# Sink-softmax normalisation in the windowed attention, and a longer, more constrained search in the instruction-ordering pass

A Trainium2 kernel in Tile, reviewed for correctness before it was run.

## The reference

~~~python
import jax, jax.numpy as jnp
from jax import lax
import numpy as np
D_MODEL = 1024
BATCH = 1
SEQ = 2048
DEPTH = 1
DN_HEADS = 4
DN_HEAD_DIM = 128
DN_WIDTH = DN_HEADS * DN_HEAD_DIM
DN_CONV = 5
DN_CHUNK = 64
N_DIR = 2
SWA_Q_HEADS = 8
SWA_KV_HEADS = 2
SWA_HEAD_DIM = 64
SWA_WIDTH = SWA_Q_HEADS * SWA_HEAD_DIM
SWA_KV_WIDTH = SWA_KV_HEADS * SWA_HEAD_DIM
WINDOW = 128
BLOCK = 128
ROPE_THETA = 10000.0
EPS = 1e-6
MIX_WIDTH = DN_WIDTH + SWA_WIDTH
SPLITS = (DN_WIDTH, DN_WIDTH, DN_WIDTH, DN_WIDTH, N_DIR * DN_HEADS, N_DIR * DN_HEADS,
          SWA_WIDTH, SWA_KV_WIDTH, SWA_KV_WIDTH, SWA_WIDTH)
IN_WIDTH = 4 * DN_WIDTH + 2 * N_DIR * DN_HEADS + 2 * SWA_WIDTH + 2 * SWA_KV_WIDTH
kernel_name = 'hybrid_gdn_swa_parallel_heads'
def rms_norm(x, w):
    xf = x.astype(jnp.float32)
    y = xf * lax.rsqrt(jnp.mean(xf * xf, axis=-1, keepdims=True) + EPS)
    return (y * w.astype(jnp.float32)).astype(x.dtype)
def l2_norm(x):
    return x * lax.rsqrt(jnp.sum(x * x, axis=-1, keepdims=True) + EPS)
def rope_tables(seq, dim):
    inv_freq = ROPE_THETA ** (-jnp.arange(0, dim, 2, dtype=jnp.float32) / dim)
    ang = jnp.arange(seq, dtype=jnp.float32)[:, None] * inv_freq[None, :]
    ang = jnp.concatenate([ang, ang], axis=-1)
    return jnp.cos(ang), jnp.sin(ang)
def rotary(x, cos, sin):
    half = x.shape[-1] // 2
    rot = jnp.concatenate([-x[..., half:], x[..., :half]], axis=-1)
    return x * cos[:, None, :] + rot * sin[:, None, :]
def centred_depthwise_conv(x, w):
    pad = (w.shape[0] - 1) // 2
    return lax.conv_general_dilated(
        x, w[:, None, :].astype(x.dtype), window_strides=(1,), padding=[(pad, pad)],
        dimension_numbers=('NWC', 'WIO', 'NWC'), feature_group_count=x.shape[-1])
def gated_delta_rule_chunked(q, k, v, g, beta):
    b, t, h, dk = q.shape
    dv = v.shape[-1]
    c = DN_CHUNK
    n = t // c
    def to_chunks(a):
        return jnp.moveaxis(a.reshape(b, n, c, h, *a.shape[3:]), 3, 1)
    q, k, v, g, beta = (to_chunks(a) for a in (q, k, v, g, beta))
    g = jnp.cumsum(g, axis=-1)
    incl = jnp.tril(jnp.ones((c, c), dtype=bool))
    strict = jnp.tril(jnp.ones((c, c), dtype=bool), -1)
    decay = jnp.exp(jnp.where(incl, g[..., :, None] - g[..., None, :], -jnp.inf))
    k_beta = k * beta[..., None]
    m = jnp.where(strict, jnp.einsum('bhncd,bhnsd->bhncs', k_beta, k) * decay, 0.0)
    eye = jnp.eye(c, dtype=q.dtype)
    t_inv = lax.linalg.triangular_solve(eye + m, jnp.broadcast_to(eye, m.shape),
                                        left_side=True, lower=True, unit_diagonal=True)
    u = jnp.einsum('bhncs,bhnse->bhnce', t_inv, v * beta[..., None])
    w = jnp.einsum('bhncs,bhnsd->bhncd', t_inv, k_beta * jnp.exp(g)[..., None])
    a_intra = jnp.where(incl, jnp.einsum('bhncd,bhnsd->bhncs', q, k) * decay, 0.0)
    def step(state, inp):
        q_i, k_i, u_i, w_i, g_i, a_i = inp
        v_new = u_i - jnp.einsum('bhcd,bhde->bhce', w_i, state)
        o = (jnp.einsum('bhcd,bhde->bhce', q_i * jnp.exp(g_i)[..., None], state)
             + jnp.einsum('bhcs,bhse->bhce', a_i, v_new))
        g_last = g_i[..., -1]
        k_dec = k_i * jnp.exp(g_last[..., None] - g_i)[..., None]
        state = state * jnp.exp(g_last)[..., None, None] + jnp.einsum('bhcd,bhce->bhde', k_dec, v_new)
        return state, o
    xs = tuple(jnp.moveaxis(a, 2, 0) for a in (q, k, u, w, g, a_intra))
    state0 = jnp.zeros((b, h, dk, dv), dtype=q.dtype)
    _, o = lax.scan(step, state0, xs)
    o = jnp.moveaxis(o, 0, 2)
    return jnp.moveaxis(o, 1, 3).reshape(b, t, h, dv)
def gated_deltanet_bidir(q, k, v, beta_logit, decay_logit, conv_w, a_log, dt_bias):
    b, s, _ = q.shape
    qkv = jax.nn.silu(centred_depthwise_conv(jnp.concatenate([q, k, v], axis=-1), conv_w))
    q, k, v = jnp.split(qkv.astype(jnp.float32), 3, axis=-1)
    q = l2_norm(q.reshape(b, s, DN_HEADS, DN_HEAD_DIM)) * (DN_HEAD_DIM ** -0.5)
    k = l2_norm(k.reshape(b, s, DN_HEADS, DN_HEAD_DIM))
    v = v.reshape(b, s, DN_HEADS, DN_HEAD_DIM)
    beta = jax.nn.sigmoid(beta_logit.astype(jnp.float32).reshape(b, s, N_DIR, DN_HEADS))
    dl = decay_logit.astype(jnp.float32).reshape(b, s, N_DIR, DN_HEADS)
    g = -jnp.exp(a_log.astype(jnp.float32)) * jax.nn.softplus(dl + dt_bias.astype(jnp.float32))
    fwd = gated_delta_rule_chunked(q, k, v, g[:, :, 0], beta[:, :, 0])
    flip = lambda a: jnp.flip(a, axis=1)
    bwd = flip(gated_delta_rule_chunked(flip(q), flip(k), flip(v), flip(g[:, :, 1]), flip(beta[:, :, 1])))
    return fwd + bwd
def windowed_gqa_with_sinks(q, k, v, q_norm_w, k_norm_w, sinks):
    b, s, _ = q.shape
    nb = s // BLOCK
    nw = WINDOW // BLOCK
    span = BLOCK + 2 * WINDOW
    grp = SWA_Q_HEADS // SWA_KV_HEADS
    cos, sin = rope_tables(s, SWA_HEAD_DIM)
    q = rotary(rms_norm(q.astype(jnp.float32).reshape(b, s, SWA_Q_HEADS, SWA_HEAD_DIM), q_norm_w), cos, sin)
    k = rotary(rms_norm(k.astype(jnp.float32).reshape(b, s, SWA_KV_HEADS, SWA_HEAD_DIM), k_norm_w), cos, sin)
    v = v.astype(jnp.float32).reshape(b, s, SWA_KV_HEADS, SWA_HEAD_DIM)
    qb = q.reshape(b, nb, BLOCK, SWA_KV_HEADS, grp, SWA_HEAD_DIM)
    def band(a):
        ap = jnp.pad(a, ((0, 0), (WINDOW, WINDOW), (0, 0), (0, 0)))
        ab = ap.reshape(b, nb + 2 * nw, BLOCK, SWA_KV_HEADS, SWA_HEAD_DIM)
        return jnp.concatenate([ab[:, i:i + nb] for i in range(2 * nw + 1)], axis=2)
    kb, vb = band(k), band(v)
    scores = jnp.einsum('bnqhgd,bnkhd->bnhgqk', qb, kb) * (SWA_HEAD_DIM ** -0.5)
    q_pos = jnp.arange(nb)[:, None] * BLOCK + jnp.arange(BLOCK)[None, :]
    k_pos = jnp.arange(nb)[:, None] * BLOCK - WINDOW + jnp.arange(span)[None, :]
    rel = k_pos[:, None, :] - q_pos[:, :, None]
    valid = (jnp.abs(rel) <= WINDOW) & (k_pos[:, None, :] >= 0) & (k_pos[:, None, :] < s)
    scores = jnp.where(valid[None, :, None, None], scores, -jnp.inf)
    sink = sinks.astype(jnp.float32).reshape(SWA_KV_HEADS, grp)[None, None, :, :, None, None]
    mx = jnp.maximum(jnp.max(scores, axis=-1, keepdims=True), sink)
    p = jnp.exp(scores - mx)
    denom = jnp.sum(p, axis=-1, keepdims=True) + jnp.exp(sink - mx)
    out = jnp.einsum('bnhgqk,bnkhd->bnqhgd', p / denom, vb)
    return out.reshape(b, s, SWA_WIDTH)
def setup_inputs(seed: int = 0) -> dict:
    key = jax.random.key(seed)
    ks = jax.random.split(key, 12)
    x = jax.random.normal(ks[0], (BATCH, SEQ, D_MODEL), jnp.float32)
    norm_w = 1.0 + 0.02 * jax.random.normal(ks[1], (DEPTH, D_MODEL), jnp.float32)
    w_in = jax.random.normal(ks[2], (DEPTH, D_MODEL, IN_WIDTH), jnp.float32) * D_MODEL ** -0.5
    dn_conv_w = jax.random.normal(ks[3], (DEPTH, DN_CONV, 3 * DN_WIDTH), jnp.float32) * DN_CONV ** -0.5
    dn_a_log = jnp.log(jax.random.uniform(ks[4], (DEPTH, N_DIR, DN_HEADS), jnp.float32, 1.0, 16.0))
    dt = jnp.exp(jax.random.uniform(ks[5], (DEPTH, N_DIR, DN_HEADS), jnp.float32,
                                    float(np.log(1e-3)), float(np.log(1e-1))))
    dn_dt_bias = dt + jnp.log(-jnp.expm1(-dt))
    dn_out_norm_w = 1.0 + 0.02 * jax.random.normal(ks[6], (DEPTH, DN_HEAD_DIM), jnp.float32)
    swa_q_norm_w = 1.0 + 0.02 * jax.random.normal(ks[7], (DEPTH, SWA_HEAD_DIM), jnp.float32)
    swa_k_norm_w = 1.0 + 0.02 * jax.random.normal(ks[8], (DEPTH, SWA_HEAD_DIM), jnp.float32)
    swa_sinks = jax.random.normal(ks[9], (DEPTH, SWA_Q_HEADS), jnp.float32)
    w_out = jax.random.normal(ks[10], (DEPTH, MIX_WIDTH, D_MODEL), jnp.float32) * MIX_WIDTH ** -0.5
    return {'x': x, 'norm_w': norm_w, 'w_in': w_in, 'dn_conv_w': dn_conv_w, 'dn_a_log': dn_a_log,
            'dn_dt_bias': dn_dt_bias, 'dn_out_norm_w': dn_out_norm_w, 'swa_q_norm_w': swa_q_norm_w,
            'swa_k_norm_w': swa_k_norm_w, 'swa_sinks': swa_sinks, 'w_out': w_out}
def reference(x, norm_w, w_in, dn_conv_w, dn_a_log, dn_dt_bias, dn_out_norm_w,
              swa_q_norm_w, swa_k_norm_w, swa_sinks, w_out):
    b, s, _ = x.shape
    cuts = []
    acc = 0
    for width in SPLITS[:-1]:
        acc += width
        cuts.append(acc)
    for l in range(DEPTH):
        h = rms_norm(x, norm_w[l])
        proj = h @ w_in[l].astype(h.dtype)
        (dn_q, dn_k, dn_v, dn_z, dn_beta, dn_decay,
         sw_q, sw_k, sw_v, sw_z) = jnp.split(proj, cuts, axis=-1)
        dn = gated_deltanet_bidir(dn_q, dn_k, dn_v, dn_beta, dn_decay,
                                  dn_conv_w[l], dn_a_log[l], dn_dt_bias[l])
        dn = rms_norm(dn, dn_out_norm_w[l]).reshape(b, s, DN_WIDTH)
        dn = dn * jax.nn.silu(dn_z.astype(jnp.float32))
        sw = windowed_gqa_with_sinks(sw_q, sw_k, sw_v, swa_q_norm_w[l], swa_k_norm_w[l], swa_sinks[l])
        sw = sw * jax.nn.silu(sw_z.astype(jnp.float32))
        mix = jnp.concatenate([dn, sw], axis=-1).astype(x.dtype)
        x = x + mix @ w_out[l].astype(x.dtype)
    return x
_drawn_inputs = setup_inputs
def setup_inputs(seed=0):
    import zlib
    import numpy as np
    out = dict(_drawn_inputs(seed))
    spreads = {}
    factors = {'norm_w': 4.28,
     'dn_out_norm_w': 6.759,
     'swa_q_norm_w': 8.0,
     'swa_k_norm_w': 8.0,
     'swa_sinks': 8.0}
    for name, (base, spread) in spreads.items():
        noise = np.random.default_rng([zlib.crc32(name.encode()), seed]).standard_normal(out[name].shape)
        drawn = base * np.exp(spread * noise) if base else spread * noise
        out[name] = __import__('jax').numpy.asarray(drawn.astype(out[name].dtype))
    for name, factor in factors.items():
        out[name] = (out[name] * factor).astype(out[name].dtype)
    return out
~~~

## The kernel before

This version passed the check below.

Parts that the change does not touch are left out, as marked.

~~~python
import heapq
from contextlib import ExitStack
import concourse.bass as bass
import concourse.tile as tile
from concourse import mybir
F32 = mybir.dt.float32
F32R = mybir.dt.float32r
AF = mybir.ActivationFunctionType
ALU = mybir.AluOpType
AX = mybir.AxisListType
PSUM = bass.MemoryType.PSUM
DRAM = bass.MemoryType.DRAM
P = 128
S = 2048
D = 1024
KC = 8
NCH = 16
HC = 8
WC = 272
NQ = 8
EPS = 1e-6
NDEC = 1
SCRATCH = 1024
NEG = -1e30
FILLF = ((0, 0, 0, 8), (0, 0, 0, 8), (0, 0, 0, 8))
SWB = (1, 1)
SWW = 2
def tile_hybrid(ctx, tc, t, out, dbg=None):
    nc = tc.nc
    V, A, G, T = nc.vector, nc.scalar, nc.gpsimd, nc.tensor
    dma = nc.sync.dma_start
    cp = ctx.enter_context(tc.tile_pool(reuse_waits="tile", name="cp", bufs=1))
    gp = ctx.enter_context(tc.tile_pool(reuse_waits="tile", name="gp", bufs=1))
    hp = ctx.enter_context(tc.tile_pool(reuse_waits="tile", name="hp", bufs=2))
    dp = ctx.enter_context(tc.tile_pool(reuse_waits="tile", name="dp", bufs=1, space=DRAM))
    def const(name, shape, src=None, dt=F32):
        a = cp.tile(shape, dt, tag=name, name=name)
# ... lines 38 to 43 left out
    mix_sw = [dp.tile([P, 4, P], F32, tag=f"mix_sw{c}", name=f"mix_sw{c}") for c in range(NCH)]
    kq_d = [dp.tile([P, 2, S], F32, tag=f"kq_d{h}", name=f"kq_d{h}") for h in range(4)]
    v_d = [dp.tile([P, S], F32, tag=f"v_d{h}", name=f"v_d{h}") for h in range(4)]
    zdn_d = [dp.tile([P, S], F32, tag=f"zdn{i}", name=f"zdn{i}") for i in range(4)]
    zsw_d = dp.tile([4, P, S], F32, tag="zsw_d", name="zsw_d")
    mix_dn = dp.tile([4, P, S], F32, tag="mix_dn", name="mix_dn")
# ... lines 50 to 55 left out
def phase_a(ctx, wide, tc, t, ident, nw, bd, gp, mix_sw, kq_d, v_d, zdn_d, zsw_d, q_pool):
    nc = tc.nc
    V, A, G, T = nc.vector, nc.scalar, nc.gpsimd, nc.tensor
    dma = nc.sync.dma_start
    ap = ctx.enter_context(tc.tile_pool(reuse_waits="tile", name="ap", bufs=1))
    sp = ctx.enter_context(tc.tile_pool(reuse_waits="tile", name="sp", bufs=2))
    with tc.using_default_side("right"):
        xp = wide.enter_context(tc.tile_pool(reuse_waits="tile", name="xp", bufs=2))
        wp = wide.enter_context(tc.tile_pool(reuse_waits="tile", name="wp", bufs=2))
        bp = ctx.enter_context(tc.tile_pool(reuse_waits="tile", name="bp", bufs=5))
        pj = wide.enter_context(tc.tile_pool(reuse_waits="tile", name="pj", bufs=3, space=PSUM))
    pss = ctx.enter_context(tc.tile_pool(reuse_waits="tile", name="pss", bufs=2, space=PSUM))
    pst = ctx.enter_context(tc.tile_pool(reuse_waits="tile", name="pst", bufs=2, space=PSUM))
    pso = ctx.enter_context(tc.tile_pool(reuse_waits="tile", name="pso", bufs=1, space=PSUM))
    def const(name, shape, src=None):
        a = ap.tile(shape, F32, tag=name, name=name)
# ... lines 72 to 90 left out
    def xprep_rows(b, then):
        xr = bp.tile([P, 1030], F32, tag="big", name=f"xr{b}_0")
        dma(xr[:, :D], t["x"][4 * b * P : (4 * b + 1) * P, :])
        for e in (b, b + 1):
            xhi[e] = xp.tile([P, KC, 512], F32R, tag="xhi", name=f"xhi{e}")
            xlo[e] = xp.tile([P, KC, 512], F32R, tag="xlo", name=f"xlo{e}")
        nwb = bp.tile([P, 1030], F32, tag="big", name="nwb")[:, :D]
        sq = xhi[b + 1].rearrange("p k s -> p (k s)")[:, :D]
        dma(nwb, t["nwr"])
        for c in range(4):
            if c:
                xr = bp.tile([P, 1030], F32, tag="big", name=f"xr{b}_{c}")
# ... lines 103 to 105 left out
            rs = sp.tile([P, 4], F32, tag="rs", name=f"rs{b}_{c}")
# ... lines 107 to 111 left out
            for k4 in range(2):
                pt = pj.tile([P, 512], F32, tag="pj", name=f"xt{b}_{c}_{k4}")
# ... lines 114 to 121 left out
    def xstat(b):
        rs = rows[b] = sp.tile([P, 4], F32, tag="rsb", name=f"rs{b}", bufs=2)
        for c in range(4):
            xr = bp.tile([P, 1030], F32, tag="big", name=f"xr{b}_{c}")
# ... lines 126 to 130 left out
    def xprep(b):
# ... lines 132 to 134 left out
        rb = pj.tile([P, 512], F32, tag="pj", name=f"rb{b}")
        for c in range(4):
            T.matmul(rb[:, c * P : (c + 1) * P], rs[:, c : c + 1].to_broadcast([P, P]), ident, start=True, stop=True)
        if b not in xhi:
            xhi[b] = xp.tile([P, KC, 512], F32R, tag="xhi", name=f"xhi{b}")
            xlo[b] = xp.tile([P, KC, 512], F32R, tag="xlo", name=f"xlo{b}")
        for k2 in range(4):
            xt = bp.tile([P, 1030], F32, tag="big", name=f"xt{b}_{k2}")
# ... lines 143 to 151 left out
    def load_w(src, n, name):
        hi = wp.tile([P, KC, WC], F32R, tag="whi", name=f"wh_{name}")
        lo = wp.tile([P, KC, WC], F32R, tag="wlo", name=f"wl_{name}")
        step = 1 if name == "kv0" else 2
        for kk in range(0, KC, step):
            if step == 1:
                st = sp.tile([P, 3 * P], F32, tag="pr", name=f"ws_{name}_{kk}", bufs=6)[:, :n].unsqueeze(1)
            else:
                st = wp.tile([P, 2, WC], F32, tag="wst", name=f"ws_{name}_{kk}")[:, :, :n]
# ... lines 161 to 164 left out
    def proj_feat(w, col, b, name):
        hi, lo = w
        cs = slice(col, col + P)
        ps = pj.tile([P, 512], F32, tag="pj", name=f"pf_{name}")
        for k in range(KC):
            T.matmul(ps, hi[:, k, cs], xhi[b][:, k], start=(k == 0), stop=False)
            T.matmul(ps, hi[:, k, cs], xlo[b][:, k], start=False, stop=False)
            T.matmul(ps, lo[:, k, cs], xhi[b][:, k], start=False, stop=(k == KC - 1))
        return ps
    def proj_seq(w, n, c, name):
        hi, lo = w
        b, o = c // 4, (c % 4) * P
        ps = pj.tile([P, 512], F32, tag="pj", name=f"pq_{name}")
        for k in range(KC):
            xh, xl = xhi[b][:, k, o : o + P], xlo[b][:, k, o : o + P]
            T.matmul(ps[:, :n], xh, hi[:, k, :n], start=(k == 0), stop=False)
            T.matmul(ps[:, :n], xl, hi[:, k, :n], start=False, stop=False)
            T.matmul(ps[:, :n], xh, lo[:, k, :n], start=False, stop=(k == KC - 1))
        return ps
    def gate_pairs(todo, half, mid=None, zp=bp):
        ws = [load_w(t["wt"][i // 2], 2 * P, f"z{i}_{half}") for i, _ in todo]
        for nb in range(2):
            for (i, dst), w in zip(todo, ws):
                o = zp.tile([P, 1030], F32, tag="big", name=f"zo{i}_{half}_{nb}")[:, :1024].rearrange("p (j s) -> p j s", j=2)
# ... lines 189 to 193 left out
                for j in range(2):
                    dma(dst[j][:, at : at + 512], o[:, j])
            if mid and nb == 0:
                mid()
    def conv_pair(i0, half):
# ... lines 199 to 201 left out
        for i in (i0, i0 + 1):
            acc = bp.tile([P, 1030], F32, tag="big", name=f"acc{i}_{half}")
            accs.append(acc)
            if half:
                G.tensor_copy(acc[:, 0:4], edge[:, i])
# ... lines 207 to 218 left out
        for j in range(2):
# ... lines 220 to 222 left out
            th = bp.tile([P, 1030], F32, tag="big", name=f"th{i}_{half}")
# ... lines 224 to 227 left out
    k2 = ap.tile([P, 2, 2, 6 * P], F32R, tag="k2", name="k2")
    v2 = ap.tile([P, 6, 2, P], F32R, tag="v2", name="v2")
    q_d = [q_pool.tile([P, 512], F32, tag=f"q_d{c}", name=f"q_d{c}") for c in range(NCH)]
    kv_d = [q_pool.tile([P, 256], F32, tag=f"kv_d{c}", name=f"kv_d{c}") for c in range(NCH)]
    def seq_chunk(w, n, c, dst, name):
        ps = proj_seq(w, n, c, name)
        sg = sp.tile([P, WC], F32, tag="sg", name=f"sg{name}", bufs=2)
# ... lines 235 to 238 left out
    def rope_tab(c, w, which):
        cs = sp.tile([P, 2, 64], F32, tag="cs", name=f"cs{which}{c}")
        dma(cs, t["cs"][:, c])
        tab = sp.tile([P, 2, 64], F32, tag="tab", name=f"tab{which}{c}")
        G.tensor_tensor(tab, cs, w, ALU.mult)
        return tab
    def rope(src, n, tab, name):
        sv = src.rearrange("p (h d) -> p h d", d=64)
        t1 = sp.tile([P, 8, 64], F32, tag="t1", name=f"t1{name}")[:, :n]
        t2 = sp.tile([P, 8, 64], F32, tag="t2", name=f"t2{name}")[:, :n]
# ... lines 249 to 252 left out
        rs = sp.tile([P, 8], F32, tag="rsq", name=f"rs{name}")[:, :n]
# ... lines 254 to 257 left out
        if n == 2:
            kd = sp.tile([P, 2, 2, 64], F32, tag="kd", name=f"kd{name}")
# ... lines 260 to 264 left out
    def kv_chunk(c):
        sl = c % 4 + 2
        if c and c % 4 == 0:
            V.tensor_copy(k2[:, :, :, 0 : 2 * P], k2[:, :, :, 4 * P : 6 * P].bitcast(F32))
            V.tensor_copy(v2[:, 0:2], v2[:, 4:6].bitcast(F32))
        kv = sp.tile([P, 2 * P], F32, tag="kv", name=f"kv{c}")
# ... lines 271 to 276 left out
        pt = pst.tile([P, 4, P], F32, tag="pst", name=f"ptk{c}")[:, :2]
# ... lines 278 to 282 left out
    def q_chunk(c):
        qq = sp.tile([P, 512], F32, tag="qq", name=f"ql{c}")
# ... lines 285 to 288 left out
        for g in range(2):
            qn = qa[:, 4 * g : 4 * g + 4]
            q2 = sp.tile([P, 4, P], F32R, tag="q2", name=f"q2_{c}_{g}", bufs=4)
            pt = pst.tile([P, 4, P], F32, tag="pst", name=f"ptq{c}_{g}")[:, :2]
            for j in range(2):
                T.transpose(pt[:, j], qn[:, 2 * j : 2 * j + 2].rearrange("p h d -> p (h d)"), ident)
            for j in range(2):
                A.activation(q2[0:64, j::2], pt[64 * j : 64 * j + 64], AF.Copy)
                V.tensor_tensor(q2[64:128, j::2], pt[64 * j : 64 * j + 64], q2[0:64, j::2].bitcast(F32), ALU.subtract)
            r.append(q2)
        return r
    def attend(c, q2):
        sl = 1 if c % 4 == 3 and c < NCH - 1 else c % 4 + 2
        lo, hi = (1 if c == 0 else 0), (2 if c == NCH - 1 else 3)
        n = (hi - lo) * P
        k0 = (sl - 1 + lo) * P
        for g in range(2):
            pr = [sp.tile([P, 3 * P], F32, tag="pr", name=f"pr{c}_{g}_{j}", bufs=6) for j in range(4)]
            st = sp.tile([P, 3, 4], F32, tag="st", name=f"st{c}_{g}")
            nm, den, es = (st[:, i] for i in range(3))
            for j in range(4):
                hh = 4 * g + j
                ps = pss.tile([P, 3 * P], F32, tag="pss", name=f"s{c}_{hh}")
                T.matmul(ps[:, :n], q2[g][:, j], k2[:, g, 0, k0 : k0 + n], start=True, stop=False)
                T.matmul(ps[:, :n], q2[g][:, j], k2[:, g, 1, k0 : k0 + n], start=False, stop=True)
                V.tensor_tensor_reduce(
                    pr[j][:, :n], ps[:, :n], mask[:, lo * P : hi * P], 1.0, sink[:, hh : hh + 1],
                    ALU.add, ALU.min, accum_out=nm[:, j : j + 1],
                )
                A.activation(
                    pr[j][:, :n], pr[j][:, :n], AF.Exp, bias=nm[:, j : j + 1], scale=-1.0, accum_out=den[:, j : j + 1]
                )
            V.tensor_tensor(es, nm, sink[:, 4 * g : 4 * g + 4], ALU.subtract)
            A.activation(es, es, AF.Exp)
            V.scalar_tensor_tensor(den, den, 1.0, es, ALU.mult, ALU.add)
            V.tensor_scalar(den, den, 2.0, None, ALU.mult)
            V.reciprocal(den, den)
            for j in range(4):
                G.tensor_scalar(pr[j][:, :n], pr[j][:, :n], den[:, j : j + 1], 1.0, ALU.mult, ALU.mult)
            po = pso.tile([P, 512], F32, tag="pso", name=f"po{c}_{g}")
            for kb in range(lo, hi):
                pt = pst.tile([P, 4, P], F32, tag="pst", name=f"pt{c}_{g}_{kb}")
                for j in range(4):
                    T.transpose(pt[:, j], pr[j][:, (kb - lo) * P : (kb - lo + 1) * P], ident)
                ph = sp.tile([P, 512], F32R, tag="ph", name=f"ph{c}_{g}_{kb}")
                pl = sp.tile([P, 512], F32R, tag="pl", name=f"pl{c}_{g}_{kb}")
# ... lines 335 to 337 left out
                vk = v2[:, sl - 1 + kb, g]
                T.matmul(po, vk, ph, start=(kb == lo), stop=False)
                T.matmul(po, vk, pl, start=False, stop=(kb == hi - 1))
            ot = sp.tile([P, 2, P], F32, tag="ot", name=f"ot{c}_{g}")
            pv = po.rearrange("p (a b n) -> p a b n", a=2, b=2)
# ... lines 343 to 346 left out
            if c < HC:
                zc = sp.tile([P, 2, P], F32, tag="zc", name=f"zc{c}_{g}", bufs=1)
# ... lines 349 to 353 left out
    for half in range(2):
# ... lines 355 to 382 left out
        for c in range(HC):
# ... lines 384 to 386 left out
            if c < HC - 1:
                kv_chunk(cc + 1)
            pend.append((cc, q_chunk(cc)))
            while pend and (pend[0][0] < cc or cc == NCH - 1):
                attend(*pend.pop(0))
            for _ in range(nfill[half][c]):
                fill.pop(0)()
            if half == 0 and c in (1, 3):
                xstat(2 + c // 2)
    return consts, late
def delta_setup(tc, t, ident, bd, gp, ap, bp, pj, q_pool):
    nc = tc.nc
    V, A, G, T = nc.vector, nc.scalar, nc.gpsimd, nc.tensor
    dma = nc.sync.dma_start
    def const(name, shape, src=None, pool=gp):
        a = pool.tile(shape, F32, tag=name, name=name)
# ... lines 403 to 405 left out
    s1 = bp.tile([P, 1030], F32, tag="big", name="su1")
    s2 = bp.tile([P, 1030], F32, tag="big", name="su2")
# ... lines 408 to 439 left out
    gps = pj.tile([P, 512], F32, tag="pj", name="gps")[:, :256].rearrange("p (a n) -> p a n", a=4)
    for d in range(2):
        gv = g[:, :, 4 * d : 4 * d + 4]
        T.matmul(gps[:, d], tri[:, d], gv, start=True, stop=True)
        T.matmul(gps[:, 2 + d], tri[:, 2], gv, start=True, stop=True)
    V.tensor_copy(gc, gps)
    negc, ngc, egt, ekd, egc = (const(nm, [P, 2, NCH, 4]) for nm in ("negc", "ngc", "egt", "ekd", "egc"))
# ... lines 447 to 455 left out
    gr_d = q_pool.tile([2, 64, P], F32, tag="gr_d", name="gr_d")
    for d in range(2):
        gt = pj.tile([P, 512], F32, tag="pj", name=f"gt{d}")[:64, :P]
# ... lines 459 to 463 left out
    for h in range(NDEC):
        for d in range(2):
            dec_d[h, d] = q_pool.tile([4, P, 512], F32, tag=f"dec{h}_{d}", name=f"dec{h}_{d}")
        for c4 in range(4):
            s4 = slice(4 * c4, 4 * c4 + 4)
            for d in range(2):
                gm = ap.tile([P, 4, P], F32, tag="gm", name=f"gm{h}_{c4}_{d}", bufs=2)
# ... lines 471 to 477 left out
def phase_b(ctx, wide, late, tc, t, ident, consts, hp, mix_dn, mix_sw, kq_d, v_d, zdn_d, zsw_d, dp, out):
    nc = tc.nc
    V, A, G, T = nc.vector, nc.scalar, nc.gpsimd, nc.tensor
    dma = nc.sync.dma_start
    def pool(name, bufs=1, stack=ctx, **kw):
        return stack.enter_context(tc.tile_pool(name=name, bufs=bufs, reuse_waits="tile", **kw))
    dmask, dnw, pw, beta, negc, ngc, egt, ekd, egc, gr_d, dec_d = consts
    def const(name, shape, src=None, pool=None):
        a = pool.tile(shape, F32, tag=name, name=name)
# ... lines 487 to 489 left out
    part_d = [dp.tile([P, D], F32, tag=f"part{c}", name=f"part{c}") for c in range(NCH)]
    def load_wo(pool, k0, name, tg=""):
        wh = pool.tile([P, 4, D], F32R, tag="woh" + tg, name=f"woh{name}", bufs=1)
        wl = pool.tile([P, 4, D], F32R, tag="wol" + tg, name=f"wol{name}", bufs=1)
        for k in range(4):
            for j in range(2):
                ns = slice(j * 512, (j + 1) * 512)
                sw = pool.tile([P, 512], F32, tag="ws", name=f"wos{name}_{k}_{j}")
# ... lines 498 to 501 left out
    def out_half(pool, bank, w, mx, src, dst, name, nb):
        wh, wl = w
        mh = pool.tile([P, 4, P], F32R, tag="mh", name=f"mh{name}", bufs=nb)
        ml = pool.tile([P, 4, P], F32R, tag="ml", name=f"ml{name}", bufs=nb)
        A.activation(mh, mx, AF.Copy)
        V.tensor_tensor(ml, mx, mh.bitcast(F32), ALU.subtract)
        for j in range(2):
            ns = slice(j * 512, (j + 1) * 512)
            xr = pool.tile([P, 512], F32, tag="ws", name=f"xr{name}_{j}")
# ... lines 511 to 518 left out
    def sw_units(pool):
        w = {}
        def weights(j):
            wh = pool.tile([P, 4, 512], F32R, tag="wohs", name=f"wohs{j}", bufs=1)
            wl = pool.tile([P, 4, 512], F32R, tag="wols", name=f"wols{j}", bufs=1)
            for k in range(4):
                st = pool.tile([P, 512], F32, tag="ws", name=f"woss{j}_{k}")
# ... lines 526 to 529 left out
        def unit(c, j, bank):
# ... lines 531 to 534 left out
            mx = pool.tile([P, 4, P], F32, tag="mx", name=f"mxs{c}_{j}", bufs=SWB[0])
            dma(mx, mix_sw[c])
            if c >= HC:
                zc = pool.tile([P, 512], F32, tag="ws", name=f"zcs{c}_{j}").rearrange("p (f s) -> p f s", f=4)
                dma(zc, zsw_d[:, :, c * P : (c + 1) * P].rearrange("f p s -> p f s"))
                G.tensor_tensor(mx, mx, zc, ALU.mult)
            mh = pool.tile([P, 4, P], F32R, tag="mh", name=f"mhs{c}_{j}", bufs=SWB[1])
            ml = pool.tile([P, 4, P], F32R, tag="ml", name=f"mls{c}_{j}", bufs=SWB[1])
            A.activation(mh, mx, AF.Copy)
            V.tensor_tensor(ml, mx, mh.bitcast(F32), ALU.subtract)
            xr = pool.tile([P, 512], F32, tag="ws", name=f"xrs{c}_{j}")
# ... lines 546 to 558 left out
    MB = 2
    ORD = (7, 8, 6, 9, 5, 10, 4, 11, 3, 12, 2, 13, 1, 14, 0, 15)
# ... lines 561 to 570 left out
    FRONT = (1, 2, 0, 3)
    FREED = (2, 0, 1, 3)
    def ma_tile(h, p):
        tag = f"ma{FREED[p] if h > 1 else p}"
        return hd[h % 2].tile([P, 4, 4, P], F32, tag=tag, name=f"ma{h}_{p}", bufs=1)
    def kv_tile(kind, h, n, name):
        p, slot = ((0, n), (1, n), (2, n) if n < 2 else (0, n - 2), (0, 2 + n) if n < 2 else (1, n - 2))[h]
        return (hd[p] if p < 2 else kx).tile([P, 4, P], F32, tag=f"{kind}{slot}", name=name, bufs=1)
    def pre_front(h):
        H = {}
        ssk = hp.tile([P, NCH], F32, tag="ssk", name=f"ssk{h}", bufs=1)
        nk = hp.tile([P, NCH], F32, tag="nk", name=f"nk{h}", bufs=1)
        bp = hp.tile([P, 2, NCH], F32, tag="bp", name=f"bp{h}")
        ssq = H["ssq"] = hp.tile([P, NCH], F32, tag="ssq", name=f"ssq{h}", bufs=3)
        ck = H["ck"] = hp.tile([P, 2, NCH], F32, tag="ck", name=f"ck{h}", bufs=3)
# ... lines 586 to 589 left out
        m_d = dp.tile([2, NCH, 4 * (32 * P + 32)], F32, tag="m_d", name=f"m_d{h}", bufs=2)
        x_d = dp.tile([2, NCH, P, 32], F32, tag="x_d", name=f"x_d{h}", bufs=2)
        for n, c4 in enumerate(FRONT):
            s4 = slice(4 * c4, 4 * c4 + 4)
            cs = slice(c4 * 512, (c4 + 1) * 512)
            kq = q1.tile([P, 2, 512], F32, tag="kq", name=f"kq{h}_{c4}", bufs=2)
            dma(kq, kq_d[h][:, :, cs])
            vt = q1.tile([P, 512], F32, tag="vt", name=f"vt{h}_{c4}", bufs=2)
            dma(vt, v_d[h][:, cs])
            gms = []
            for d in range(2):
                gm = q1.tile([P, 4, P], F32, tag="gm", name=f"dc{h}_{c4}_{d}", bufs=4)
# ... lines 602 to 612 left out
            for j, ss in ((0, ssk), (1, ssq)):
                tr = ps_t.tile([P, 4, P], F32, tag="tr", name=f"tr{h}_{c4}_{j}")
# ... lines 615 to 619 left out
                for c in range(4):
                    cc = 4 * c4 + c
                    src = ks[c4] if j == 0 else tr
                    jk = q1.tile([P, P], F32, tag="jk", name=f"jk{h}_{c4}_{j}_{c}", bufs=3)
# ... lines 624 to 631 left out
            for c2 in range(2):
                gh = ps_g.tile([P, 2, 2, P], F32, tag="gh", name=f"gh{h}_{c4}_{c2}")
# ... lines 634 to 650 left out
            tr = ps_t.tile([P, 4, P], F32, tag="tr", name=f"trv{h}_{c4}")
# ... lines 652 to 664 left out
    def solve(h, H):
        m_d, x_d, _ = H["solve"]
        L = qa.tile([P, 32, 32], F32, tag="L", name=f"L{h}")
        X = qa.tile([P, 32, 32], F32, tag="X", name=f"X{h}")
        lv = [m_d[d].rearrange("u (p y) -> (u p) y", p=4)[:, : 32 * P] for d in range(2)]
        lv = [a.rearrange("q (r x) -> q r x", x=P)[:, :, :32] for a in lv]
        lt = q1.tile([P, 2, 512], F32, tag="kq", name=f"lt{h}", bufs=2).rearrange("p a s -> p (a s)")
# ... lines 672 to 678 left out
        for c in range(31):
            n = 31 - c
            tm = qa.tile([P, 256], F32, tag="tm", name=f"tm{h}_{c}")
# ... lines 682 to 688 left out
    def invert(h, H):
        _, x_d, mp = H["solve"]
        for hi in range(4):
# ... lines 692 to 694 left out
            for d, c4 in ((0, hi), (1, 3 - hi)):
                xc = qb.tile([P, 4, 32], F32, tag="xc", name=f"xc{h}_{d}_{c4}", bufs=4)
                xt = qb.tile([P, 4, 32], F32, tag="xt", name=f"xt{h}_{d}_{c4}", bufs=4)
# ... lines 698 to 700 left out
            g = qb.tile([P, 4, P], F32, tag="g", name=f"g{h}_{hi}", bufs=2)
# ... lines 702 to 709 left out
            def prod(j, lhs, rhs):
                o = ps_i[(hi + j) % 2].tile([P, 4, P], F32, tag="inv", name=f"pi{j}_{h}_{hi}")
# ... lines 712 to 718 left out
            b1 = qb.tile([P, 4, P], F32, tag="b1", name=f"b1{h}_{hi}", bufs=2)
# ... lines 720 to 735 left out
    def scan(h, H):
# ... lines 737 to 739 left out
        for i in range(NCH):
            for d in range(2):
# ... lines 742 to 745 left out
                if i:
                    kqc = rp.tile([P, 2, P], F32, tag=f"kqc{d}", name=f"kqc{nm}", bufs=4)
                    dma(kqc, kq_d[h][:, :, sc])
                    pk = ps_s.tile([P, P], F32, tag="pk", name=f"pk{nm}")
                    T.matmul(pk, kqc[:, 0], st[d], start=True, stop=True)
                    r = rp.tile([P, P], F32, tag="r", name=f"r{nm}")
# ... lines 752 to 756 left out
                py = ps_s.tile([P, P], F32, tag="py", name=f"py{nm}")
                po = ps_s.tile([P, 3, P], F32, tag="po", name=f"po{nm}", bufs=2)
                T.matmul(py, ma[d, c4][:, cl, 0], r, start=True, stop=True)
                if i:
                    T.matmul(po[:, 2], kqc[:, 1], st[d], start=True, stop=True)
                if i < NCH - 1:
                    yk = rp.tile([P, P], F32, tag="yk", name=f"yk{nm}", bufs=3)
                    A.activation(yk, py, AF.Copy, scale=ck[:, d, c : c + 1])
                y = rp.tile([P, P], F32, tag="y", name=f"y{nm}", bufs=3)
                A.activation(y, py, AF.Copy)
                if i < NCH - 1:
                    T.matmul(po[:, 0], ks[c4][:, cl], yk, start=True, stop=True)
                    s_new = rp.tile([P, P], F32, tag=f"S{d}", name=f"S{nm}", bufs=3)
                    if i:
# ... lines 771 to 775 left out
                    st[d] = s_new
                T.matmul(po[:, 1], ma[d, c4][:, cl, 1], y, start=True, stop=True)
                if c4 not in oacc:
                    oacc[c4] = rp.tile([P, 4, P], F32, tag="oacc", name=f"oacc{h}_{c4}", bufs=5)
# ... lines 780 to 791 left out
    def post(h, H, groups):
# ... lines 793 to 795 left out
        so = rp.tile([P, 2, 8], F32, tag="so", name=f"sso{nm}")
        for k, c4 in enumerate(groups):
            for c in range(4):
                jk = rp.tile([P, P], F32, tag="jko", name=f"jko{nm}_{k}_{c}", bufs=3)
# ... lines 800 to 806 left out
    def post_rows(h, oa, so, c4):
# ... lines 808 to 810 left out
        tr = ps_s.tile([P, 4, P], F32, tag="po", name=f"tro{nm}", bufs=2)
        for c in range(4):
            T.transpose(tr[:, c], oa[:, c], ident)
        zt = rp.tile([P, 512], F32, tag="zt", name=f"zt{nm}")
# ... lines 815 to 817 left out
    def bank(k):
        return lambda nm: (ps_t, ps_g, ps_i[0], ps_i[1])[k].tile([P, 512], F32, tag=("tr", "gh", "inv", "inv")[k], name=nm)
    with tc.using_default_side("right"):
        zp = pool("zp", 2, stack=wide)
    H = pre_front(0)
# ... lines 823 to 831 left out
    with tc.using_default_side("right"):
        rp = pool("rp", 2)
        hd.append(pool("hd1"))
        ps_s = pool("ps_s", space=PSUM)
        kx = pool("kx", stack=pre_stack)
        swp = pool("swp", SWW, stack=pre_stack)
    fill = sw_units(swp)
    for h in range(3):
        scan(h, H)
        H = pre_front(h + 1)
# ... lines 842 to 850 left out
    def out_dn(c):
        sc = slice(c * P, (c + 1) * P)
        mx = op.tile([P, 4, P], F32, tag="mx", name=f"mxd{c}", bufs=2)
        dma(mx, mix_dn[:, :, sc].rearrange("f p s -> p f s"))
        out_half(op, lambda j, nm: ps_c.tile([P, 512], F32, tag="pc", name=nm), w, mx, part_d[c], out[sc, :], f"d{c}", 2)
# ... lines 856 to 858 left out
ENGINES = ("PE", "DVE", "Activation", "Pool", "SP")
LAG = {"PE": 205, "DVE": 140, "Activation": 160, "Pool": 120, "SP": 2400}
SAME = {"PE": 0, "DVE": 115, "Activation": 130, "Pool": 120, None: 0}
SBUF_BYTES = 229344 - SCRATCH - 128
def set_order(tc):
    insts, boundaries = [], []
    for i in tc.nc.cur_bb.bb.instructions:
        eng = str(i.engine).split(".")[1]
        if i.opcode == "TilePoolBoundary":
            boundaries.append(str(i))
        elif eng in ENGINES:
            insts.append((i, eng))
    n = len(insts)
    tiles = {x.name: x for x in tc.tiles}
# ... lines 873 to 879 left out
    def run(a):
        inside = a.tensor.name in tiles and bass.MemoryType.DRAM not in str(tiles[a.tensor.name].space)
        r = 1
        for step, c in reversed(list(a.ap)[1:] if inside else list(a.ap)):
            if step != r:
                break
            r *= c
        return min(r, 2048)
    def box(a, shape):
# ... lines 889 to 892 left out
        for s in stride:
            lo.append(off // s)
            off %= s
        hi = list(lo)
        for step, count in a.ap:
            if step > 0 and count > 1:
                d = next(d for d, s in enumerate(stride) if s <= step)
                hi[d] += -(-(count - 1) * step // stride[d])
        for d in range(len(shape) - 1, 0, -1):
# ... lines 902 to 907 left out
    started = [[] for _ in range(n)]
    def edge(a, b, written=False):
        if a != b and (a, b) not in seen:
            seen.add((a, b))
            succ[a].append(b)
        if written:
            wrote.add((a, b))
    used, hist = {}, {}
    for k, (i, eng) in enumerate(insts):
        touched = [(a, False) for a in aps(i.ins)] + [(a, True) for a in aps(i.outs)]
        for a, w in touched:
            name = a.tensor.name
            if name not in tiles:
                continue
            x = tiles[name]
            psum = bass.MemoryType.PSUM in str(x.space)
            b = box(a, list(x.shape))
            used.setdefault(name, []).append(k)
            past = hist.setdefault(name, [])
            for k2, e2, w2, b2 in past:
                if (w or w2) and (
                    (psum and (e2 == "PE") != (eng == "PE"))
                    or all(p <= s and r <= q for p, q, r, s in list(zip(b[0], b[1], b2[0], b2[1]))[1:])
                ):
                    edge(k2, k, w2)
            if psum and eng != "PE" and past and past[-1][1] != "PE" and past[-1][0] != k:
                if past[-1][1] == eng:
                    started[past[-1][0]].append(k)
                else:
                    edge(past[-1][0], k)
            past.append((k, eng, w, b))
    home, stacks, spans, gone, behind = {}, {}, {}, [], {}
    pools = {p.name: p for p in tc.info.pools}
    for text in boundaries:
# ... lines 942 to 946 left out
        if op == "release":
            stacks[space, side].pop()
            gone.append(name)
            continue
        grain, top = (2048, 16384) if bass.MemoryType.PSUM in space else (32, SBUF_BYTES)
        st = stacks.setdefault((space, side), [0])
        need = 0
        for tag, m in p.tag_meta.items():
            need += -(-m.max_size_bytes // P // grain) * grain * m.bufs
            home[f"{tag}_{name}_{p.id}"] = (name, m.bufs)
        st.append(st[-1] + need)
        lo, hi = (st[-2], st[-1]) if side == "left" else (top - st[-1], top - st[-2])
        spans[name] = (space, lo, hi)
        behind[name] = [o for o in gone if spans[o][0] == space and spans[o][1] < hi and lo < spans[o][2]]
    def gate(before, after):
        v = len(succ)
        succ.append([])
        for k in before:
            edge(k, v)
# ... lines 966 to 968 left out
    ring, first = {}, {}
    for x in sorted((x for x in tc.tiles if x.tag in home and x.name in used), key=lambda x: used[x.name][0]):
        name, bufs = home[x.tag]
        users.setdefault(name, []).extend(used[x.name])
        k = used[x.name][0]
        if x.tag in first:
            started[first[x.tag]].append(k)
        for j in dict.fromkeys(used[x.name]):
            if j != k:
                started[k].append(j)
        first[x.tag] = k
        r = ring.setdefault(x.tag, [])
        if len(r) >= bufs:
            gate(used[r[-bufs]], used[x.name])
        r.append(x.name)
    for name, olds in behind.items():
        if olds and name in users:
            gate([k for o in olds for k in users.get(o, [])], users[name])
    second = [k for x in used if x.startswith("xhi2_") for k in used[x]]
# ... lines 988 to 992 left out
    for x in first_loads:
        loads.append(next(k for k in used[next(u for u in used if u.startswith(x))] if insts[k][1] == "SP"))
    for a, b in zip(loads, loads[1:]):
        started[a].append(b)
    for x in used:
        k = used[x][0]
        if insts[k][1] == "SP" and k not in loads:
            started[loads[-1]].append(k)
    def cost(i, eng):
        o = aps(i.outs)
        m, ins = size(o[0]), aps(i.ins)
        if eng == "SP":
            return 500
        if eng == "PE":
            if i.is_transpose:
                return 110
# ... lines 1009 to 1011 left out
        scalars = sum(size(a) == 1 for a in ins)
        if eng == "Activation":
            short = len(o[0].ap) > 2 and o[0].ap[-1][1] <= 64
            return 60 + 0.86 * m + 85 * (scalars > 0) + 110 * (len(o) > 1) + 100 * short
        m = max([m] + [size(a) for a in ins])
        if eng == "DVE":
            if i.opcode == "Reciprocal":
                return 70 + 6.2 * m
            if i.opcode == "TensorScalarPtr" and len(ins) - scalars < 2:
                return 60 + 0.6 * m
            return 70 + 1.04 * m + 55 * (scalars > 0) + 10 * (i.opcode == "ISA")
# ... lines 1023 to 1025 left out
    total = len(succ)
    dur = [cost(i, e) for i, e in insts] + [0] * (total - n)
    eng = [e for _, e in insts] + [None] * (total - n)
    move, late = [0.0] * total, [0.0] * total
    nxt, prv = [[] for _ in range(total)], [[] for _ in range(total)]
    for k in range(total):
        if eng[k] == "SP":
            a = aps(insts[k][0].outs)[0]
            count = a.ap[0][1] * size(a)
# ... lines 1035 to 1037 left out
            late[k] = 2000 * any(spread)
        lag = LAG[eng[k]] + move[k] + late[k] if k < n else 0
        if eng[k] == "PE" and not insts[k][0].is_transpose and "float32r" not in str(insts[k][0].ins[0].dtype):
            lag += 40
        if eng[k] == "Activation" and len(aps(insts[k][0].outs)) > 1:
            lag += 90
        for s in succ[k]:
            if eng[s] == eng[k] != "SP":
                nxt[k].append((s, SAME[eng[k]] * ((k, s) in wrote)))
            else:
                nxt[k].append((s, lag))
        for s in started[k] if k < n else ():
            nxt[k].append((s, None))
        for s, d in nxt[k]:
            prv[s].append((k, d))
    def port(i, e):
        psum = any(bass.MemoryType.PSUM in str(tiles[a.tensor.name].space) for a in aps(i.ins) if a.tensor.name in tiles)
        two = sum(a.tensor.name in tiles and (size(a) > 1 or e == "Pool") for a in aps(i.ins)) > 1
        return two and not psum
    port = {k for k, (i, e) in enumerate(insts) if e in ("DVE", "Pool") and port(i, e)}
    shares = {k for k in port if eng[k] == "DVE" and dur[k] > 300}
    slow = [0.0] * total
    def stretch(begin, queue):
        busy = [(begin[k], begin[k] + dur[k]) for k in queue["DVE"] if k in shares]
        j = 0
        for k in queue["Pool"]:
            if k in port:
                continue
            t, need = begin[k], dur[k]
            while j < len(busy) and busy[j][1] <= t:
                j += 1
            while j < len(busy) and busy[j][0] < t + need:
                need -= max(busy[j][0] - t, 0)
                t = max(busy[j][0], t)
# ... lines 1072 to 1076 left out
                j += 1
            slow[k] = (slow[k] + t + need - begin[k] - dur[k]) / 2
    def plan(order, forward):
        to, back = (nxt, prv) if forward else (prv, nxt)
        left, at = [len(x) for x in back], [0.0] * total
        later, ready = {e: [] for e in ENGINES}, {e: [] for e in ENGINES}
        free, queue = dict.fromkeys(ENGINES, 0.0), {e: [] for e in ENGINES}
        begin, bus, held = [0.0] * total, 0.0, 0.0
        def release(k, t):
            todo = [(k, t)]
            while todo:
                k, t = todo.pop()
                for s, d in to[k]:
                    if d is not None:
                        at[s] = max(at[s], t + dur[k] + slow[k] + d)
                    else:
                        at[s] = max(at[s], t if forward else t + dur[k] + slow[k] - dur[s] - slow[s])
                    left[s] -= 1
                    if left[s]:
                        continue
                    if eng[s]:
                        heapq.heappush(later[eng[s]], (at[s], s))
                    else:
                        begin[s] = at[s]
                        todo.append((s, at[s]))
        for k in range(total):
            if not back[k] and eng[k]:
                heapq.heappush(later[eng[k]], (0.0, k))
            elif not back[k]:
                release(k, 0.0)
        for _ in range(n):
            t, e = min(
                (free[e] if ready[e] else max(free[e], later[e][0][0]), e) for e in ENGINES if ready[e] or later[e]
            )
            while later[e] and later[e][0][0] <= t:
                k = heapq.heappop(later[e])[1]
                heapq.heappush(ready[e], (order[k], k))
            k = heapq.heappop(ready[e])[1]
            queue[e].append(k)
            if k in port:
                t = max(t, held)
                held = t + dur[k]
            begin[k] = t
            free[e] = t + dur[k] + slow[k]
            if e == "SP":
                release(k, max(t, bus))
# ... lines 1123 to 1129 left out
    for k in topo:
        for s, _ in nxt[k]:
            left[s] -= 1
            if not left[s]:
                topo.append(s)
    assert len(topo) == total
    rank = [0.0] * total
    for k in reversed(topo):
        rank[k] = max([dur[k]] + [rank[s] if d is None else rank[s] + dur[k] + d for s, d in nxt[k]])
    now, best = plan([-r for r in rank], True), None
    for i in range(12):
        if i < 8:
            stretch(*now[1:])
        back = plan([-(b + d) for b, d in zip(now[1], dur)], False)
        now = plan([-(b + d) for b, d in zip(back[1], dur)], True)
        if i >= 7 and (best is None or now[0] < best[0]):
            best = now
    end, begin, queue = best
    info = mybir.DependencyInfo(mybir.DependencyClass.NoSync, mybir.DependencyReason.DATA)
    for e in ENGINES:
        for a, b in zip(queue[e], queue[e][1:]):
            tc.add_manual_dep(insts[b][0], insts[a][0].name, info, reason="order")
    return end
def layout(inputs):
# ... lines 1154 to 1179 left out
    r = {
        "x": x, "xT": np.ascontiguousarray(x.T).reshape(KC, P, S), "wt": wt, "wkv": wkv, "wq": kt(sq),
        "nwr": np.tile(g["norm_w"][0], (P, 1)), "nwt": g["norm_w"][0].reshape(KC, P).T, "cw": cw, "wout": kt(g["w_out"][0]),
# ... lines 1183 to 1188 left out
def kernel(**inputs):
# ... lines 1190 to 1192 left out
    arrays = layout(inputs)
    nc = bacc.Bacc("TRN2", target_bir_lowering=False, num_devices=1, dynamic_dma_scratch_size=SCRATCH)
    t = {k: nc.dram_tensor(k, v.shape, mybir.dt.from_np(v.dtype), kind="ExternalInput").ap() for k, v in arrays.items()}
    out = nc.dram_tensor("out", (S, D), F32, kind="ExternalOutput").ap()
    with tile.TileContext(nc, schedule_with_timeline_sim=True) as tc:
        with ExitStack() as ctx:
            tile_hybrid(ctx, tc, t, out)
# ... lines 1200 to 1203 left out
~~~

## The change

The softmax denominator is formed with one Vector add instead of a fused multiply-add plus a doubling. The factor of one half moves into the second scalar of the GpSimd scaling that already follows, which saves one Vector instruction per head group. The ordering pass now keeps TensorE instructions that touch one PSUM tile in program order. It then runs 120 further backward/forward planning rounds, every fourth one restarting from the best plan with pseudo-random priority noise, and keeps the shortest plan.

~~~diff
--- before.py
+++ after.py
@@ -319,13 +319,12 @@
                     pr[j][:, :n], pr[j][:, :n], AF.Exp, bias=nm[:, j : j + 1], scale=-1.0, accum_out=den[:, j : j + 1]
                 )
             V.tensor_tensor(es, nm, sink[:, 4 * g : 4 * g + 4], ALU.subtract)
             A.activation(es, es, AF.Exp)
-            V.scalar_tensor_tensor(den, den, 1.0, es, ALU.mult, ALU.add)
-            V.tensor_scalar(den, den, 2.0, None, ALU.mult)
+            V.tensor_tensor(den, den, es, ALU.add)
             V.reciprocal(den, den)
             for j in range(4):
-                G.tensor_scalar(pr[j][:, :n], pr[j][:, :n], den[:, j : j + 1], 1.0, ALU.mult, ALU.mult)
+                G.tensor_scalar(pr[j][:, :n], pr[j][:, :n], den[:, j : j + 1], 0.5, ALU.mult, ALU.mult)
             po = pso.tile([P, 512], F32, tag="pso", name=f"po{c}_{g}")
             for kb in range(lo, hi):
                 pt = pst.tile([P, 4, P], F32, tag="pst", name=f"pt{c}_{g}_{kb}")
                 for j in range(4):
@@ -934,8 +933,12 @@
                 if past[-1][1] == eng:
                     started[past[-1][0]].append(k)
                 else:
                     edge(past[-1][0], k)
+            if psum and eng == "PE":
+                mate = next((p for p in reversed(past) if p[1] == "PE"), None)
+                if mate and mate[0] != k:
+                    started[mate[0]].append(k)
             past.append((k, eng, w, b))
     home, stacks, spans, gone, behind = {}, {}, {}, [], {}
     pools = {p.name: p for p in tc.info.pools}
     for text in boundaries:
@@ -1143,8 +1146,20 @@
         back = plan([-(b + d) for b, d in zip(now[1], dur)], False)
         now = plan([-(b + d) for b, d in zip(back[1], dur)], True)
         if i >= 7 and (best is None or now[0] < best[0]):
             best = now
+    seed = 1
+    def noise(width):
+        nonlocal seed
+        seed = (seed * 1103515245 + 12345) % 2**31
+        return width * (seed / 2**30 - 1)
+    for i in range(120):
+        width = (0, 1000)[i % 4 == 0]
+        start = best if i % 4 == 0 else now
+        back = plan([-(b + d) + noise(width) for b, d in zip(start[1], dur)], False)
+        now = plan([-(b + d) for b, d in zip(back[1], dur)], True)
+        if now[0] < best[0]:
+            best = now
     end, begin, queue = best
     info = mybir.DependencyInfo(mybir.DependencyClass.NoSync, mybir.DependencyReason.DATA)
     for e in ENGINES:
         for a, b in zip(queue[e], queue[e][1:]):
~~~

## The check

The check is the build for the chip, then a run in the instruction-level simulator with its race detector on. The run must end, and the outputs must be finite and agree with the reference within bounds. The ways it can end:

A. it passes
B. a data race: two accesses to the same memory (SBUF, PSUM or DRAM) that nothing orders, a PSUM bank conflict among them
C. a semaphore race: a wait that different increments can meet, or an increment or clear that is not ordered with a wait and can change what the wait sees
D. deadlock or hang: instructions wait on each other for ever, whether the build finds the cycle, the simulator stops, or the run times out
E. NaN or inf turns up in an output or on the way
F. wrong values: finite, but they differ from the reference by more than the check allows
G. a read of memory that was never written or still holds another tile's data, or an access out of bounds
H. the build refuses the kernel: no space, an operand or instruction that the hardware rules do not allow, or a check of the builder such as low-precision accumulation
I. the chip stops the program with an error

## The review, before the run

**Softmax arithmetic.** The old chain computed `1/(2*(den+es))` and scaled `pr` by it and by 1.0. The new chain computes `1/(den+es)` and scales by it and by 0.5. Doubling and halving are exact in fp32 at these magnitudes, so the values agree apart from any rounding inside the reciprocal.

The sum stays away from zero, because `nm` is the minimum of the negated scores and the sink value. Either one exponential in `den` or `es` itself is therefore about 1. No new infinity appears.

**Operands.** `den` and `es` are `[P, 4]` fp32 slices of `st`, both starting at partition 0, so the two SBUF inputs share a quadrant. The call has the same form as `V.tensor_tensor(es, nm, sink..., ALU.subtract)` two lines above. The GpSimd call keeps its form of one pointer scalar and one immediate; only the immediate changes. All operands are in SBUF.

**Ordering of `st`, `pr`.** The four Exp accumulations write `den` columns, the add reads them, and the reciprocal and the GpSimd scalings follow. All are ordinary tile accesses, so Tile places the waits. Removing one in-place write of `den` removes no ordering that something else relied on.

**New PE chain.** `mate` is the latest earlier PE entry in the same tile's history, and `mate[0] != k` excludes a self edge. The edge always runs from a lower to a higher instruction index.
- A cycle would need a backward edge, and the visible candidates are the SP load edges such as `started[loads[-1]].append(k)`.
- The chain links only PE work inside one PSUM tile. The early `xt{b}_{c}_{k4}` tiles take their transposes from one `xr`, so no path to an earlier load is added.
- `assert len(topo) == total` would expose a cycle, and none could be constructed.

**PSUM.**
- Accumulating groups (`pf_`, `pq_`, `s{c}_{hh}`, `po{c}_{g}`) overlap their own region and were already ordered by `edge`.
- Disjoint writes in one bank were previously free to swap: transposes into `pt[:, j]`. They now follow program order, so the order agrees with any same-bank dependency Tile records.
- PE against ACT/DVE keeps a full edge, and consecutive non-PE accesses stay chained.
- The Trainium skill's PSUM page says a `first_mm` matmul clears written-bits across the whole bank and its quadrants. The visible groups that share a bank, in `scan`, `xprep` and `gps`, are single matmuls with `start=True, stop=True`, so no partial sum is lost.

**Search loop.** `noise` changes only heap priorities. `plan` still releases an instruction only when `left[s]` reaches zero, so every plan respects all edges.
- `noise(0)` is zero.
- `best` is set from `i >= 7` onward, so it is never None here.
- `start[1]` has length `total`, matching `dur`.
- `nonlocal seed` binds the local of `set_order`, and the seed is fixed, so the build is repeatable.

**Slots and pools.** A new plan must not ask for a tile before its slot is free. `gate(used[r[-bufs]], used[x.name])` orders every use of the older tile before the newer one. `started[first[x.tag]]` keeps first writes of a tag in order, and `behind` does the same for reused pool space. Noisy plans obey all three.

**Races.** The emitted order edges are `NoSync` and only add order. Tile still derives its own semaphores from the accesses. A different legal order therefore changes which waits are needed, not whether they are emitted.

**Build time.** The loop adds 240 calls to `plan` against about 25 before. At an estimated ten to twenty thousand instructions, that is on the order of a minute or two of Python.

**Least trusted place.** A noisy plan could pick an order that conflicts with a Tile dependency the model lacks, for instance where `box` is narrower than Tile's tracking of a DRAM tile such as `m_d`. The build would then report a cycle. The overlap test drops dimension 0, which errs towards more edges. One visible gap, PE against PE in a bank, is closed by this change.

Chances: A 0.87, B 0.01, C 0.01, D 0.05, E 0.01, F 0.02, G 0.01, H 0.02, I 0.00.

Forecast: A.

## The result

The version passed the check. It also gave the right result on a Trainium2 chip.

## An earlier try

An earlier version of this change deadlocked:

~~~text
DeadlockException: Deadlock detected!
Tile xr1_0_553 (needed by I-554, InstDMACopy from kernel.py::127) is waiting for a slot of tag 'big' of pool 'bp' (bufs=5); all of that tag's slots are held by nwb_222, xr0_0_216, xr0_1_272, xr0_2_322, xr0_3_372.
If the tiles on a line above must be live at the same time, raise bufs= for their tag or give some of them another tag.
  line 1208, in kernel: with tile.TileContext(nc, schedule_with_timeline_sim=True) as tc:
~~~

From that version to this one:

~~~diff
--- before.py
+++ after.py
@@ -928,18 +928,22 @@
                     (psum and (e2 == "PE") != (eng == "PE"))
                     or all(p <= s and r <= q for p, q, r, s in list(zip(b[0], b[1], b2[0], b2[1]))[1:])
                 ):
                     edge(k2, k, w2)
             if psum and eng != "PE" and past and past[-1][1] != "PE" and past[-1][0] != k:
                 if past[-1][1] == eng:
                     started[past[-1][0]].append(k)
                 else:
                     edge(past[-1][0], k)
+            if psum and eng == "PE":
+                mate = next((p for p in reversed(past) if p[1] == "PE"), None)
+                if mate and mate[0] != k:
+                    started[mate[0]].append(k)
             past.append((k, eng, w, b))
     home, stacks, spans, gone, behind = {}, {}, {}, [], {}
     pools = {p.name: p for p in tc.info.pools}
     for text in boundaries:
         op, name = text.split("op=")[1].split(" ")[0], text.split("pool=")[1].split()[0]
         p = pools[name]
         space, side = str(p.space), str(p.side)
         if bass.MemoryType.DRAM in space:
             continue
~~~

## Which parts matter

Each of these was run through the same check:

- the change without its part at lines 323 to 327 (from `V.scalar_tensor_tensor(den, den, 1.0, es, ALU.mult, ALU.add)`) of the kernel before: passed the check
- the change without its part at lines 938 to 938 (from `past.append((k, eng, w, b))`) of the kernel before: deadlocked ("DeadlockException: Deadlock detected! / Tile xr1_0_553 (needed by I-554, InstDMACopy from kernel.py::127) is waiting for a slot of tag 'big' of pool 'bp' (bufs=5); all of that tag's slots are held by nwb_222, xr0_0_216, xr0_1_272, xr0_2_322, xr0_3_372. / If the tiles on a line above must be live at the same time, raise bufs= for their tag or give some of them another tag.")
- the change without its part at lines 1147 to 1147 (from `end, begin, queue = best`) of the kernel before: passed the check

## Why

**PE order inside one PSUM tile decides the result.** With the softmax and search edits in place but without the `mate` lines, the build deadlocked. With the lines added and nothing else altered, it passed. The part-left-out run and the earlier try give the same report.

In `set_order`, PE against another engine on one PSUM tile gets a full edge through `(psum and (e2 == "PE") != (eng == "PE"))`. PE against PE got an edge there only where the boxes overlap. `started[k].append(j)` kept a tile's first use in front, but after it the transposes into separate slices of one bank, as in `T.transpose(pt[:, j], ...)`, were free to change places in the plan.

Tile tracks same-bank pairs within a tensor in program order. The plan's chain, laid down by `tc.add_manual_dep(insts[b][0], insts[a][0].name, info, reason="order")`, can then demand the opposite order, and neither instruction can go.

The new lines take the latest earlier PE entry of the tile and append `k` to `started[mate[0]]`. In `plan` such an edge counts in `left[s]`. In a forward plan the later PE instruction therefore cannot enter the ready heap before the earlier one has been popped, whatever priority it holds.

**Reading the deadlock report.** In code order the holders come first: `xr0_0`, `nwb`, `xr0_1`, `xr0_2` and `xr0_3`, all named in `xprep_rows`. The waiter `xr1_0` comes later, in `xstat`. The later load waits for the users of an earlier tile, which is the ordinary direction.

The planner models this wait too: `gate(used[r[-bufs]], used[x.name])` with bufs=5 puts the sixth tile behind every use of the first. So the full tag is most likely a symptom: some user of those rows could not run. Raising `bufs=`, as the message offers, would then leave the conflicting order in place; this was not run.

**The new edges add no cycle.** They always run from a lower to a higher index inside one tile. `assert len(topo) == total` would have stopped the build otherwise, and it passed. An edge drawn backwards would have clashed with the overlapping accumulations, which `edge(k2, k, w2)` already orders forward.

**The search.** `noise` changes heap priorities only, and `left[s]` still holds every instruction back. `best` is set from `i >= 7`, so `start = best` is never None. The fixed seed makes the noise the same in every build. A freer search is only as safe as the edge list, because every dependency it lacks is open to reordering.

**The softmax.** The old chain scaled by `1/(2*(den+es))`; the new one scales by `1/(den+es)` and by 0.5. Dropping the doubling while keeping 1.0 would have doubled every windowed-attention output. The version without this part passed as well, so it is not needed for the pass.

**Not settled.** No run shows which two instructions conflicted, so the swap of disjoint writes is inferred from the code and from the effect of the added lines. The softmax edit alone, with neither `mate` nor the search, was not run. Whether the random search or the changed instruction stream exposed the missing order is therefore open. `mate` alone was not run either, nor were other seeds or round counts. The passes do not show whether a noisy plan was ever chosen.

## On a chip

The plan rests on estimated costs such as `LAG` and `cost`, so a pass does not show that those estimates match the chip's own speeds; the PSUM page of the Trainium skill says that two engines in one bank and quadrant at once raise an error status and can give wrong data. The stated run on a Trainium2 chip gave the right result; the first point rests on the code, the second on that page.

## The review in hindsight

The forecast was right, and the deciding step was in the PSUM part: "Disjoint writes in one bank were previously free to swap", followed by "They now follow program order, so the order agrees with any same-bank dependency Tile records." The runs fit this, since taking those lines away brings the deadlock back. The review also named the failure to fear, a noisy plan that conflicts with "a Tile dependency the model lacks".

One step carried less than it seemed to. The slot paragraph ended with "Noisy plans obey all three", which agrees with the code but does not rule out a deadlock that shows up at a slot. The earlier try had the same three rules and still stopped at a slot of tag `big`. Slot rules do not help when a user of the held tile is blocked by an order conflict elsewhere. The review likewise expected the build to "report a cycle", while the tool reported a full tag.

## What to carry to other kernels

When a kernel imposes its own instruction order on top of Tile, check that its edge list covers every pair Tile orders, including disjoint writes by one engine into the same PSUM bank. Make this check again whenever the search or the instruction stream changes, because a plan that built before does not show that the list is complete. When the build reports a full tag, place holder and waiter in code order; if the later tile merely waits for earlier ones, look for what blocks the users of the earlier ones before raising `bufs=`.
